# A change to a kernel

A Trainium2 kernel in raw Bass. Each change is traced through the code before it is run; then its result is given, and at the end why.

## The inputs

From the reference program:

~~~python
D_MODEL = 1024
BATCH = 1
SEQ = 2048
DEPTH = 2
BLOCK = 128
MLA_HEADS = 6
MLA_Q_RANK = 192
MLA_KV_RANK = 128
MLA_NOPE = 64
MLA_ROPE = 32
MLA_V = 64
DIFF_HEADS = 4
DIFF_QK = 32
DIFF_V = 64
SWA_HEADS = 6
SWA_KV_HEADS = 2
SWA_DIM = 64
WINDOW = 128
W_MLA = MLA_HEADS * MLA_V
W_DIFF = DIFF_HEADS * DIFF_V
W_SWA = SWA_HEADS * SWA_DIM
D_MIX = W_MLA + W_DIFF + W_SWA
IN_SIZES = (MLA_Q_RANK, MLA_KV_RANK, MLA_ROPE,
            DIFF_HEADS * 2 * DIFF_QK, DIFF_HEADS * 2 * DIFF_QK, W_DIFF,
            W_SWA, SWA_KV_HEADS * SWA_DIM, SWA_KV_HEADS * SWA_DIM,
            D_MIX)
D_IN = sum(IN_SIZES)
REL_BUCKETS = 32
REL_MAX_DIST = 128
BIAS_HEADS = DIFF_HEADS + SWA_HEADS
ROPE_THETA = 10000.0
DEEPNORM_ALPHA = (2 * DEPTH) ** 0.25
DEEPNORM_BETA = (8 * DEPTH) ** -0.25
kernel_name = "hymba_style_mla_diff_swa_encoder"
_drawn_inputs = setup_inputs
def setup_inputs(seed: int = 0) -> dict:
    key = jax.random.key(seed)
    ks = jax.random.split(key, 14)
    f32 = jnp.float32
    nrm = lambda k, shape, sc: jax.random.normal(k, shape, f32) * sc
    return {
        "x": nrm(ks[0], (BATCH, SEQ, D_MODEL), 1.0),
        "w_in": nrm(ks[1], (DEPTH, D_MODEL, D_IN), D_MODEL ** -0.5),
        "mla_q_norm": 1.0 + nrm(ks[2], (DEPTH, MLA_Q_RANK), 0.02),
        "mla_kv_norm": 1.0 + nrm(ks[3], (DEPTH, MLA_KV_RANK), 0.02),
        "mla_w_uq": nrm(ks[4], (DEPTH, MLA_Q_RANK, MLA_HEADS * (MLA_NOPE + MLA_ROPE)), MLA_Q_RANK ** -0.5),
        "mla_w_ukv": nrm(ks[5], (DEPTH, MLA_KV_RANK, MLA_HEADS * (MLA_NOPE + MLA_V)), MLA_KV_RANK ** -0.5),
        "diff_lambda": nrm(ks[6], (DEPTH, 4, DIFF_QK), 0.1),
        "diff_subln": 1.0 + nrm(ks[7], (DEPTH, DIFF_V), 0.02),
        "swa_sink": nrm(ks[8], (DEPTH, SWA_HEADS), 0.5),
        "rel_bias": nrm(ks[9], (REL_BUCKETS, BIAS_HEADS), 0.3),
        "w_out": nrm(ks[10], (DEPTH, D_MIX, D_MODEL), DEEPNORM_BETA * D_MIX ** -0.5),
        "ln_g": 1.0 + nrm(ks[11], (DEPTH, D_MODEL), 0.02),
        "ln_b": nrm(ks[12], (DEPTH, D_MODEL), 0.02),
    }
def setup_inputs(seed=0):
    import zlib
    import numpy as np
    out = dict(_drawn_inputs(seed))
    spreads = {}
    factors = {'mla_q_norm': 8.0,
     'mla_kv_norm': 8.0,
     'mla_w_uq': 3.834,
     'mla_w_ukv': 3.647,
     'diff_lambda': 8.0,
     'diff_subln': 8.0,
     'swa_sink': 64.0,
     'rel_bias': 4.791}
    for name, (base, spread) in spreads.items():
        noise = np.random.default_rng([zlib.crc32(name.encode()), seed]).standard_normal(out[name].shape)
        drawn = base * np.exp(spread * noise) if base else spread * noise
        out[name] = __import__('jax').numpy.asarray(drawn.astype(out[name].dtype))
    for name, factor in factors.items():
        out[name] = (out[name] * factor).astype(out[name].dtype)
    return out
~~~

## The kernel

This version passes the check below. Parts that the changes do not touch are left out, as marked.

~~~python
import math
from contextlib import ExitStack
import numpy as np
import concourse.bass as bass
from concourse import mybir
ALU = mybir.AluOpType
ACT = mybir.ActivationFunctionType
F32 = mybir.dt.float32
F32R = mybir.dt.float32r
AX = mybir.AxisListType
ds = bass.ds
DEPTH = 2
SEQ = 2048
D = 1024
P = 128
KD = D // P
NB = SEQ // P
CH = 512
NCH = SEQ // CH
MLA_HEADS, Q_RANK, KV_RANK, NOPE, ROPE, DV = 6, 192, 128, 64, 32, 64
DIFF_HEADS, DIFF_QK = 4, 32
SWA_HEADS, SWA_KV, SWA_DIM, WINDOW = 6, 2, 64, 128
GRP = SWA_HEADS // SWA_KV
D_MIX = (MLA_HEADS + DIFF_HEADS + SWA_HEADS) * DV
REL_BUCKETS, REL_MAX_DIST = 32, 128
BIAS_HEADS = DIFF_HEADS + SWA_HEADS
# ... lines 27 to 31 left out
T_CQ, T_CQ_KR, T_CKV, T_V, T_GATE, T_DQ, T_DK, T_SQ, T_SK = 0, 1, 2, 3, 6, 14, 16, 18, 21
N_RAW, N_SPLIT = 14, 8
N_TILES = N_RAW + N_SPLIT
V_HEADS = MLA_HEADS + DIFF_HEADS + SWA_KV
# ... lines 36 to 38 left out
def build(nc, x, w_in, q_norm, kv_norm, w_uq, w_uk, w_uv, lam_vecs, subln, sink, rel_bias,
          w_out, ln_g, ln_b, c_ident, c_rope, c_onehot, c_window, c_sides, c_blocks, c_rows,
          c_pairs, out):
    dram = lambda name, shape: nc.dram_tensor(name, shape, F32).ap()
# ... lines 43 to 46 left out
    raw_d = dram("raw_d", (N_RAW, P, SEQ))
    split_d = dram("split_d", (2, N_SPLIT * P, SEQ))
    mq_d = dram("mq_d", (MLA_HEADS, 2, NOPE + ROPE, SEQ))
    mk_d = dram("mk_d", (MLA_HEADS, 2, NOPE, SEQ))
    kr_d = dram("kr_d", (2, ROPE, SEQ))
    v_d = dram("v_d", (V_HEADS, P, NB, DV))
    o_d = dram("o_d", (D_MIX, SEQ))
    x1_d = dram("x1_d", (SEQ, D))
    with ExitStack() as top:
        ident = top.enter_context(nc.sbuf_tensor("ident", [P, P], F32))
        ident_r = top.enter_context(nc.sbuf_tensor("ident_r", [P, P], F32R))
        ones = top.enter_context(nc.sbuf_tensor("ones", [P, P], F32))
        psum = top.enter_context(nc.psum_tensor("psum", [P, 8, 512], F32))
# ... lines 60 to 62 left out
        for layer in range(DEPTH):
# ... lines 64 to 74 left out
def stage(shared, name):
# ... lines 76 to 78 left out
    def sem(n):
        used.append(nc.alloc_semaphore(f"{name}_{n}"))
        return used[-1]
# ... lines 82 to 85 left out
    sb = lambda n, shape, dt=F32: ctx.enter_context(nc.sbuf_tensor(f"{name}_{n}", shape, dt))
    two = lambda n: [sem(f"{n}{b}") for b in range(2)]
# ... lines 88 to 90 left out
    nc, top, ident, ident_r, ones, psum = shared
    ctx, sb, sem, two = stage(shared, "tab")
# ... lines 93 to 95 left out
        spread = sb("spread", [REL_BUCKETS, BIAS_HEADS, P])
# ... lines 97 to 102 left out
        rows = sb("rows", [32, 2])
# ... lines 104 to 107 left out
        blocks = sb("blocks", [32, SEQ])
# ... lines 109 to 192 left out
def input_projection(shared, layer, x, w_in, raw_d, split_d):
    nc, top, ident, ident_r, ones, psum = shared
    ctx, sb, sem, two = stage(shared, f"in{layer}")
    with ctx:
# ... lines 197 to 199 left out
        w_raw = sb("w_raw", [P, 2, KD, P])
# ... lines 201 to 205 left out
        x_loaded, w_loaded, raw_stored = two("x_loaded"), two("w_loaded"), two("raw_stored")
        hi_stored, lo_stored = sem("hi_stored"), sem("lo_stored")
# ... lines 208 to 216 left out
        with nc.Block() as block:
# ... lines 218 to 270 left out
            def _(pe):
                with pe.Fori(0, NB // 2) as i:
                    for b in range(2):
                        pe.wait_ge(x_loaded[b], i * 16 + 16)
                        pe.wait_ge(x_lo_ready, i * 2 + (b + 1))
                        for k in range(KD):
                            last = nc.tensor.transpose(psum[:, 2 * b + k // 4, k % 4 * P:(k % 4 + 1) * P],
                                                       x_rows[:, b, k * P:(k + 1) * P], ident[:, :])
                        last.then_inc(x_turned, 1)
                pe.wait_ge(x_lo_ready, NB + 2)
                with pe.Fori(0, N_TILES // 2) as i:
                    for b in range(2):
# ... lines 283 to 285 left out
                        for k in range(KD):
                            for n, (w, xt) in enumerate(((w_hi, x_hi), (w_hi, x_lo), (w_lo, x_hi))):
                                for c in range(NCH):
                                    last = nc.tensor.matmul(psum[:, 4 * b + c, :], w[:, b, k, :],
                                                            xt[:, k, c * CH:(c + 1) * CH],
                                                            start=(k == 0 and n == 0), stop=(k == KD - 1 and n == 2))
                        last.then_inc(h_psum, 1)
            @block.scalar
            def _(act):
# ... lines 295 to 300 left out
                with act.Fori(0, N_RAW // 2) as i:
                    for b in range(2):
                        act.wait_ge(h_psum, i * 2 + (b + 3))
                        act.wait_ge(raw_stored[b], i * 16 + 16)
                        nc.scalar.activation(h_raw[:, b, 0:half], banks(b, 0, 2), ACT.Copy).then_inc(act_out, 1)
                with act.Fori(0, N_SPLIT // 2) as i:
                    for b in range(2):
                        act.wait_ge(h_psum, i * 2 + (N_RAW + b + 3))
                        act.wait_ge(hi_stored, i * 32 + (16 * b + 16))
                        act.wait_ge(dve_out, i * 2 + (N_RAW + b + 2))
                        nc.scalar.activation(h_hi[:, :], banks(b, 0, 4), ACT.Copy).then_inc(act_out, 1)
            @block.vector
            def _(dve):
# ... lines 314 to 317 left out
                dve.sem_inc(hi_stored, 16)
                dve.sem_inc(lo_stored, 16)
                with dve.Fori(0, NB // 2) as i:
                    for b in range(2):
                        dve.wait_ge(x_hi_ready, i * 2 + (b + 1))
                        at = ds(i * (2 * P) + b * P, P)
                        nc.vector.tensor_tensor(x_lo[:, :, at], turned(b), x_hi[:, :, at], ALU.subtract
                                                ).then_inc(x_lo_ready, 1)
                with dve.Fori(0, N_RAW // 2) as i:
                    for b in range(2):
                        dve.wait_ge(h_psum, i * 2 + (b + 3))
                        dve.wait_ge(raw_stored[b], i * 16 + 16)
                        nc.vector.tensor_copy(h_raw[:, b, half:SEQ], banks(b, 2, 4)).then_inc(dve_out, 1)
                with dve.Fori(0, N_SPLIT // 2) as i:
                    for b in range(2):
                        dve.wait_ge(act_out, i * 2 + (N_RAW + b + 3))
                        dve.wait_ge(lo_stored, i * 32 + (16 * b + 16))
                        nc.vector.tensor_tensor(h_lo[:, :], banks(b, 0, 4), h_hi[:, :], ALU.subtract
                                                ).then_inc(dve_out, 1)
def latent_projection(shared, layer, raw_d, q_norm, kv_norm, w_uq, w_uk, w_uv, c_rope,
# ... lines 338 to 580 stand in the diff
    ctx, sb, sem, two = stage(shared, f"{kind}{layer}")
    mla = kind == "mla"
    M = 1 if mla else 2
    HEADS = MLA_HEADS if mla else DIFF_HEADS
    K = NOPE + ROPE if mla else P
    OPS = 2 if mla else 2
    SCALE = MLA_SCALE if mla else DIFF_SCALE
    V0 = 0 if mla else MLA_HEADS
    STEPS = 2 * NB
    GROUPS = STEPS // 2
    PAIRS = HEADS // 2
    HALF = SEQ // 2
    with ctx:
# ... lines 594 to 601 left out
        diag = sb("diag", [P, 2, 2, P])
# ... lines 603 to 605 left out
        sums = sb("sums", [P, 2, 4])
        loaded, v_loaded, o_stored = two("loaded"), two("v_loaded"), two("o_stored")
        scored, maxed, shifted, exped, summed, inverted, diag_ready = (
            sem(n) for n in ("scored", "maxed", "shifted", "exped", "summed", "inverted", "diag_ready"))
        turn_done, copied, pv_done, odd_out, total_out, o_ready = (
            two("turn_done"), two("copied"), sem("pv_done"), sem("odd_out"), sem("total_out"), sem("o_ready"))
        if not mla:
# ... lines 613 to 616 left out
            lam_loaded, lam_chain, dots_ready, dots_exp, ratio_ready, mixed = (
                sem(n) for n in ("lam_loaded", "lam_chain", "dots_ready", "dots_exp", "ratio_ready", "mixed"))
# ... lines 619 to 621 left out
        with nc.Block() as block:
            @block.sync
            def _(sp):
                def load(head, b):
                    one = lambda ap: ap.rearrange("o r n -> (o r) n")
                    inc = lambda dst, src: sp.dma_start(dst.bitcast(F32), src).then_inc(loaded[b], 16)
# ... lines 628 to 632 left out
                    else:
                        for m in range(2):
                            for r, (pq, pk) in enumerate(((0, 0), (1, 0), (0, 1))):
                                at = slice(r * DIFF_QK, (r + 1) * DIFF_QK)
# ... lines 637 to 667 left out
            def _(pe):
                def scores(i, n, m, half):
                    b, qb = n // NB, n % NB
                    at = slice(qb * P, (qb + 1) * P)
# ... lines 672 to 674 left out
                    if mla:
                        terms = [(q_op[:, b, x_, at], y_) for x_, y_ in ((0, 0), (0, 1), (1, 0))]
                    else:
                        terms = [(q_op[:, b, m, at], m)]
# ... lines 679 to 683 left out
                    for n_, (c, q, k_, cols) in enumerate(ops):
                        first = all(o[0] != c for o in ops[:n_])
                        final = all(o[0] != c for o in ops[n_ + 1:])
                        last = nc.tensor.matmul(psum[:, c, cols], q, k_, start=first, stop=final)
                    last.then_inc(scored, 1)
                def turns(i, n, c):
# ... lines 690 to 695 left out
                    for k in range(4):
                        kb = 4 * c + k
                        last = nc.tensor.transpose(psum[:, 4 + c % 2, k * P:(k + 1) * P],
                                                   probs[:, n % 2, 0, kb * P:(kb + 1) * P], ident[:, :])
                    last.then_inc(turn_done[c % 2], 1)
                def pv(i, g, part):
# ... lines 702 to 708 left out
                    for kb in range(8 * part, 8 * part + 8):
                        e = kb % 2
                        last = nc.tensor.matmul(psum[e * DV:(e + 1) * DV, 6 + g % 2, 0:2 * P], v_op[:, b, kb, :],
# ... lines 712 to 883 left out
    nc, top, ident, ident_r, ones, psum = shared
    ctx, sb, sem, two = stage(shared, f"win{layer}")
# ... lines 886 to 905 left out
        inv = sb("inv", [P, 2, GRP])
# ... lines 907 to 912 left out
        before = [0]
# ... lines 914 to 1045 left out
def output_projection(shared, layer, x, raw_d, o_d, subln, w_out, ln_g, ln_b, c_pairs, dst):
    nc, top, ident, ident_r, ones, psum = shared
    ctx, sb, sem, two = stage(shared, f"out{layer}")
# ... lines 1049 to 1051 left out
    with ctx:
        w_raw = sb("w_raw", [P, 2, D])
# ... lines 1054 to 1060 left out
        pairs = sb("pairs", [P, P])
# ... lines 1062 to 1071 left out
        consts, w_loaded, o_loaded, g_loaded = sem("consts"), two("w_loaded"), sem("o_loaded"), sem("g_loaded")
        x_loaded, y_stored = two("x_loaded"), two("y_stored")
        w_hi_ready, w_lo_ready, const_ready = sem("w_hi_ready"), sem("w_lo_ready"), sem("const_ready")
        sq_ready, sq_psum, rms_ready, root_ready, inv_ready, normed = (
            sem(n) for n in ("sq_ready", "sq_psum", "rms_ready", "root_ready", "inv_ready", "normed"))
# ... lines 1077 to 1082 left out
        with nc.Block() as block:
# ... lines 1084 to 1117 left out
            def _(pe):
                def squares(c):
# ... lines 1120 to 1122 left out
                    for t in range(NT):
                        last = nc.tensor.matmul(psum[:, 6 + t, :], pairs[:, :], sq[:, t, :], start=True, stop=True)
                    last.then_inc(sq_psum, 1)
                squares(0)
                for c in range(NCH):
# ... lines 1128 to 1130 left out
                    for t in range(TB):
# ... lines 1132 to 1134 left out
                        at = slice(t * P, (t + 1) * P)
                        for k in range(KD):
                            for m, (zt, w) in enumerate(((z_hi[:, c % 2], w_hi), (z_hi[:, c % 2], w_lo), (z_lo, w_hi))):
                                for f in range(D // CH):
                                    last = nc.tensor.matmul(psum[:, 2 * (n % 3) + f, :], zt[:, k, at],
# ... lines 1140 to 1179 left out
            def _(dve):
                def gating(c):
# ... lines 1182 to 1193 left out
                    nc.vector.reciprocal(sig[:, :, :], sig[:, :, :]).then_inc(gated, 1)
                    dve.wait_ge(normed, c + 1)
                    nc.vector.tensor_tensor(o_in[:, :, :], o_in[:, :, :], gate[:, :, :], ALU.mult).then_inc(gated, 1)
                    dve.wait_ge(gated, g0 + 3)
                    nc.vector.tensor_tensor(o_in[:, :, :], o_in[:, :, :], sig[:, :, :], ALU.mult).then_inc(gated, 1)
# ... lines 1199 to 1203 left out
                def norm(n):
# ... lines 1205 to 1210 left out
                    nc.vector.scalar_tensor_tensor(res[:, e, :], x_in[:, e, :], ALPHA,
                                                   psum[:, b:b + 2, :].rearrange("p a n -> p (a n)"),
                                                   ALU.mult, ALU.add).then_inc(summed, 1)
                    dve.wait_ge(summed, n + 1)
                    for f in range(2):
                        nc.vector.bn_stats(stats[:, e, f, :], res[:, e, f * CH:(f + 1) * CH]).then_inc(stats_ready, 1)
# ... lines 1217 to 1222 left out
                    nc.vector.tensor_scalar(res[:, e, :], res[:, e, :], moments[:, e, 0:1], rstd[:, e:e + 1],
                                            ALU.subtract, ALU.mult).then_inc(centred, 1)
# ... lines 1225 to 1233 left out
def t5_buckets():
# ... lines 1235 to 1239 left out
    large = exact + (np.log(nf / np.float32(exact)) / np.float32(math.log(REL_MAX_DIST / exact))
                     * np.float32(half - exact)).astype(np.int32)
    return np.where(rel > 0, half, 0) + np.where(n < exact, n, np.minimum(large, half - 1))
def constants():
    f32 = np.float32
    buckets = t5_buckets()
    onehot = (buckets[None, :] == np.arange(REL_BUCKETS)[:, None]).astype(f32)
    pos = np.arange(SEQ, dtype=f32)
    freq = f32(10000.0) ** (-np.arange(ROPE // 2, dtype=f32) / f32(ROPE // 2))
    ang = (pos[:, None] * freq[None, :]).astype(f32).T
    cos, sin = np.cos(ang).astype(f32), np.sin(ang).astype(f32)
    rel = np.arange(3 * P)[None, :] - P - np.arange(P)[:, None]
    kb, qb = np.arange(NB)[:, None], np.arange(SEQ)[None, :] // P
    far = f32(1.0 / DIFF_SCALE)
    left, right = (kb <= qb - 2) * far, (kb >= qb + 2) * far
# ... lines 1255 to 1261 stand in the diff
        "c_blocks": np.tile(kb == qb, (2, 1)).astype(f32),
        "c_rows": np.stack([lo_rows, 1 - 2 * lo_rows], 1).astype(f32),
        "c_pairs": np.kron(np.eye(2), np.ones((DV, DV))).astype(f32),
    }
def projection_columns():
    sizes = (Q_RANK, KV_RANK, ROPE, DIFF_HEADS * 2 * DIFF_QK, DIFF_HEADS * 2 * DIFF_QK, DIFF_HEADS * DV,
             SWA_HEADS * SWA_DIM, SWA_KV * SWA_DIM, SWA_KV * SWA_DIM, D_MIX)
    ends = np.cumsum(sizes)
    cq, ckv, kr, dq, dk, dv, sq, sk, sv, gate = (np.arange(e - s, e) for s, e in zip(sizes, ends))
    swapped = np.concatenate([kr[ROPE // 2:], kr[:ROPE // 2]])
    return np.concatenate([cq, kr, swapped, ckv, dv, sv, gate, dq, dk, sq, sk])
def kernel(**inputs):
    import concourse.bacc as bacc
    from concourse.bass_utils import run_bass_kernel_spmd
    a = {k: np.asarray(v) for k, v in inputs.items()}
    w_in = a["w_in"][:, :, projection_columns()].reshape(DEPTH, KD, P, N_TILES, P)
# ... lines 1278 to 1289 stand in the diff
        "subln": np.concatenate([a["diff_subln"]] * 2, -1).reshape(DEPTH, P, 1),
        "sink": a["swa_sink"],
        "rel_bias": a["rel_bias"],
        "w_out": a["w_out"],
        "ln_g": a["ln_g"],
        "ln_b": a["ln_b"],
    } | constants()
    arrays = {k: np.ascontiguousarray(v) for k, v in arrays.items()}
    nc = bacc.Bacc("TRN2", target_bir_lowering=False, num_devices=1)
    ins = [nc.dram_tensor(f"in_{k}", v.shape, mybir.dt.from_np(v.dtype), kind="ExternalInput").ap()
           for k, v in arrays.items()]
    out = nc.dram_tensor("out", (SEQ, D), F32, kind="ExternalOutput").ap()
# ... lines 1302 to 1304 left out
~~~

## The check

Each version is built for the chip and then run in the instruction-level simulator with its race detector on. The run must end, and the outputs must be finite and agree with the reference within bounds. A version can fail by a data race, a semaphore race, a deadlock, NaN or inf, wrong values, a read of memory that it has not written, or a refusal by the build. The simulator fills memory that was never written with NaN and refuses most reads of bytes that still belong to an earlier tile.

## Change 1, to the kernel above

~~~diff
--- before.py
+++ after.py
@@ -338,243 +338,280 @@
                       mq_d, mk_d, kr_d, v_d):
     nc, top, ident, ident_r, ones, psum = shared
     ctx, sb, sem, two = stage(shared, f"lat{layer}")
-    QW = NOPE + 2 * ROPE
-    R0, R1 = NOPE, NOPE + ROPE
+    QW = MLA_HEADS * (NOPE + 2 * ROPE)
+    RANK_B = Q_RANK - P
+    NORMS = ((Q_RANK, 1.0 / Q_RANK), (KV_RANK, 1.0 / KV_RANK))
+    N_VT = T_GATE - T_V
+    TILES = [(t * P, "q") for t in range(6)] + [(t * P, "k") for t in range(3)]
+    R1, S1, RS2 = 3, 4, 5
+    JOBS = [("kr", None, slice(2 * ROPE, 3 * ROPE))] + [("nope", t, slice(0, P)) for t in range(3)]
+    JOBS += [("rot", None, slice(0, P)), ("rot", None, slice(0, 2 * ROPE))] + [("key", 6 + t, slice(0, P)) for t in range(3)]
+    DVE_OPS = ["kr_a", "kr_b", "lo0", "lo1", "lo2", "lo3", "a0", "b0", "a1", "b1", "lo4", "lo5", "lo6", "lo7", "lo8"]
+    after = {name: n + 1 for n, name in enumerate(DVE_OPS)}
+    freed = ["lo1", "lo2", "lo3", "a0", "b0", "b1", "lo6", "lo7", "lo8"]
     with ctx:
-        c_a = sb("c_a", [P, SEQ])
-        c_b = sb("c_b", [P, SEQ])
-        c_k = sb("c_k", [P, SEQ])
-        sq_a = sb("sq_a", [P, SEQ])
-        sq_b = sb("sq_b", [P, SEQ])
-        rms = sb("rms", [P, 2, SEQ])
-        rope = sb("rope", [P, SEQ])
+        c = sb("c", [P, 3, SEQ])
+        vt = sb("vt", [P, SEQ])
+        squares = sb("squares", [P, 2, SEQ])
+        cos = sb("cos", [P, SEQ])
+        sin = sb("sin", [P, SEQ])
         gains = sb("gains", [P, 3])
+        means = sb("means", [P, 2 * NB])
+        powers = sb("powers", [P, 2 * NB])
+        inv = sb("inv", [P, 2 * NB])
+        diag = sb("diag", [P, 2, 4, P])
         hi = sb("hi", [P, 3, SEQ], F32R)
         lo = sb("lo", [P, 3, SEQ], F32R)
-        wq_raw = sb("wq_raw", [P, 2, MLA_HEADS * QW])
-        wq_hi = sb("wq_hi", [P, 2, MLA_HEADS * QW], F32R)
-        wq_lo = sb("wq_lo", [P, 2, MLA_HEADS * QW], F32R)
-        wk_raw = sb("wk_raw", [P, 2, MLA_HEADS * DV])
+        w_raw = sb("w_raw", [P, 2, QW])
+        wq_hi = sb("wq_hi", [P, 2, QW], F32R)
+        wq_lo = sb("wq_lo", [P, 2, QW], F32R)
         wk_hi = sb("wk_hi", [P, 2, MLA_HEADS * DV], F32R)
         wk_lo = sb("wk_lo", [P, 2, MLA_HEADS * DV], F32R)
-        out_hi = sb("out_hi", [P, SEQ], F32R)
-        out_lo = sb("out_lo", [P, SEQ], F32R)
-        rot_a = sb("rot_a", [R1, SEQ])
-        rot_b = sb("rot_b", [R1, SEQ])
-        c_loaded, w_loaded, vt_loaded = sem("c_loaded"), sem("w_loaded"), sem("vt_loaded")
-        w_ready, sq_ready, norm_psum, rms_ready, root_ready = (
-            sem(n) for n in ("w_ready", "sq_ready", "norm_psum", "rms_ready", "root_ready"))
-        inv_ready, normed, hi_ready, lo_ready = (sem(n) for n in ("inv_ready", "normed", "hi_ready", "lo_ready"))
-        proj, nope_hi, nope_lo, rot_ab, rotated, rot_hi, rot_lo = (
-            sem(n) for n in ("proj", "nope_hi", "nope_lo", "rot_ab", "rotated", "rot_hi", "rot_lo"))
-        hi_stored, lo_stored, v_psum, v_out, v_stored = (
-            sem(n) for n in ("hi_stored", "lo_stored", "v_psum", "v_out", "v_stored"))
-        v_mla = sb("v_mla", [P, MLA_HEADS, NB, DV])
+        out_hi = sb("out_hi", [P, 2, SEQ], F32R)
+        out_lo = sb("out_lo", [P, 2, SEQ], F32R)
         v_turned = sb("v_turned", [P, 2, NB, DV])
-        rows_q = (P, Q_RANK - P)
-        pairs = MLA_HEADS // 2
-        N_VT = T_GATE - T_V
-        flat = lambda n, m, r=slice(0, P): psum[r, n:m, :].rearrange("p a n -> p (a n)")
+        rot_a, rot_b = squares[:, 0, :], squares[:, 1, :]
+        v_mla = c[:, :, :].rearrange("p a (u b d) -> p (a u) b d", u=2, d=DV)
+        rot2_a, rot2_b = vt[:, :], v_turned[:, :, :, :].rearrange("p h b d -> p (h b d)")
+        c_loaded, w_loaded, wk_loaded, vt_loaded = sem("c_loaded"), sem("w_loaded"), sem("wk_loaded"), sem("vt_loaded")
+        wq_ready, wk_ready, powers_set, sq_ready, sums, means_ready, inv_ready, diag_ready, spread = (
+            sem(n) for n in ("wq_ready", "wk_ready", "powers_set", "sq_ready", "sums", "means_ready",
+                             "inv_ready", "diag_ready", "spread"))
+        normed, hi_ready, lo_ready, proj, act_hi, dve_done, rotated = (
+            sem(n) for n in ("normed", "hi_ready", "lo_ready", "proj", "act_hi", "dve_done", "rotated"))
+        out_stored, v_psum, v_out, v_stored = two("out_stored"), sem("v_psum"), sem("v_out"), sem("v_stored")
+        flat = lambda t, r=slice(0, P): psum[r, 4 * (t % 2):4 * (t % 2) + 4, :].rearrange("p a n -> p (a n)")
+        c_rows = (slice(0, P), slice(0, RANK_B), slice(0, P))
+        def stores(j):
+            kind, tile, rows = JOBS[j]
+            if kind == "kr":
+                return [(lambda p: kr_d[p], rows)]
+            if kind == "nope":
+                return [(lambda p, h=2 * tile + u: mq_d[h, p, 0:NOPE], slice(u * NOPE, (u + 1) * NOPE)) for u in range(2)]
+            if kind == "key":
+                return [(lambda p, h=2 * (tile - 6) + u: mk_d[h, p], slice(u * NOPE, (u + 1) * NOPE)) for u in range(2)]
+            first = 0 if rows.stop == P else 4
+            return [(lambda p, h=first + u: mq_d[h, p, NOPE:], slice(u * ROPE, (u + 1) * ROPE))
+                    for u in range(rows.stop // ROPE)]
+        stored_after = [[0, 0]]
+        for j in range(len(JOBS)):
+            now = list(stored_after[-1])
+            now[j % 2] += 32 * len(stores(j))
+            stored_after.append(now)
         with nc.Block() as block:
             @block.sync
             def _(sp):
-                for dst, src in ((c_a[:, :], raw_d[T_CQ]), (c_b[:, :], raw_d[T_CQ_KR]), (c_k[:, :], raw_d[T_CKV]),
-                                 (rope[R0:P, :], c_rope), (gains[:, 0:1], q_norm[layer, 0:P, :]),
-                                 (gains[0:rows_q[1], 1:2], q_norm[layer, P:Q_RANK, :]),
+                sp.dma_start(vt[:, :], raw_d[T_V]).then_inc(vt_loaded, 16)
+                for dst, src in ((c[:, 0, :], raw_d[T_CQ]), (c[:, 1, :], raw_d[T_CQ_KR]), (c[:, 2, :], raw_d[T_CKV]),
+                                 (cos[:, :], c_rope[0]), (sin[:, :], c_rope[1]), (gains[:, 0:1], q_norm[layer, 0:P, :]),
+                                 (gains[0:RANK_B, 1:2], q_norm[layer, P:Q_RANK, :]),
                                  (gains[:, 2:3], kv_norm[layer])):
                     sp.dma_start(dst, src).then_inc(c_loaded, 16)
-                for dst, src in ((wq_raw[:, 0, :], w_uq[layer, 0:P, :]),
-                                 (wq_raw[0:rows_q[1], 1, :], w_uq[layer, P:Q_RANK, :]),
-                                 (wk_raw[:, 0, :], w_uk[layer]), (wk_raw[:, 1, :], w_uv[layer])):
-                    sp.dma_start(dst, src).then_inc(w_loaded, 16)
-                sp.wait_ge(rot_hi, 1)
-                sp.dma_start(kr_d[0], out_hi[R0:R1, :].bitcast(F32)).then_inc(hi_stored, 16)
-                sp.wait_ge(rot_lo, 1)
-                sp.dma_start(kr_d[1], out_lo[R0:R1, :].bitcast(F32)).then_inc(lo_stored, 16)
-                for h in range(MLA_HEADS):
-                    sp.wait_ge(nope_hi, h + 1)
-                    sp.wait_ge(rot_hi, h + 2)
-                    sp.dma_start(mq_d[h, 0], out_hi[0:R1, :].bitcast(F32)
-                                 ).then_inc(hi_stored, 16)
-                    sp.wait_ge(nope_lo, h + 1)
-                    sp.wait_ge(rot_lo, h + 2)
-                    sp.dma_start(mq_d[h, 1], out_lo[0:R1, :].bitcast(F32)
-                                 ).then_inc(lo_stored, 16)
-                for j in range(pairs):
-                    sp.wait_ge(nope_hi, MLA_HEADS + j + 1)
-                    for u in range(2):
-                        sp.dma_start(mk_d[2 * j + u, 0], out_hi[u * NOPE:(u + 1) * NOPE, :].bitcast(F32)
-                                     ).then_inc(hi_stored, 16)
-                    sp.wait_ge(nope_lo, MLA_HEADS + j + 1)
-                    for u in range(2):
-                        sp.dma_start(mk_d[2 * j + u, 1], out_lo[u * NOPE:(u + 1) * NOPE, :].bitcast(F32)
-                                     ).then_inc(lo_stored, 16)
-                sp.wait_ge(hi_stored, 16 * (1 + MLA_HEADS + 2 * pairs))
-                sp.wait_ge(lo_stored, 16 * (1 + MLA_HEADS + 2 * pairs))
-                sp.wait_ge(v_out, NB)
-                sp.dma_start(v_d[0:MLA_HEADS].rearrange("h p b d -> p h (b d)"),
-                             v_mla[:, :, :, :].rearrange("p h b d -> p h (b d)")).then_inc(v_stored, 16)
+                sp.dma_start(w_raw[:, 0, :], w_uq[layer, 0:P, :]).then_inc(w_loaded, 16)
+                sp.dma_start(w_raw[0:RANK_B, 1, :], w_uq[layer, P:Q_RANK, :]).then_inc(w_loaded, 16)
+                sp.wait_ge(wq_ready, 4)
+                sp.dma_start(w_raw[:, 0, 0:MLA_HEADS * DV], w_uk[layer]).then_inc(wk_loaded, 16)
+                sp.dma_start(w_raw[:, 1, 0:MLA_HEADS * DV], w_uv[layer]).then_inc(wk_loaded, 16)
                 for t in range(N_VT):
-                    sp.dma_start(sq_a[:, :], raw_d[T_V + t]).then_inc(vt_loaded, 16)
-                    sp.wait_ge(v_out, NB + 4 * (t + 1))
+                    sp.wait_ge(v_out, 4 * (t + 1))
                     h = MLA_HEADS + 2 * t
                     sp.dma_start(v_d[h:h + 2].rearrange("h p b d -> p h (b d)"),
                                  v_turned[:, :, :, :].rearrange("p h b d -> p h (b d)")).then_inc(v_stored, 16)
-                    sp.wait_ge(v_stored, 16 * (t + 2))
+                    if t + 1 < N_VT:
+                        sp.dma_start(vt[:, :], raw_d[T_V + t + 1]).then_inc(vt_loaded, 16)
+                for j in range(len(JOBS)):
+                    sp.wait_ge(act_hi, j + 1)
+                    for dst, rows in stores(j):
+                        sp.dma_start(dst(0), out_hi[rows, j % 2, :].bitcast(F32)).then_inc(out_stored[j % 2], 16)
+                    sp.wait_ge(dve_done, after[f"lo{j}"])
+                    for dst, rows in stores(j):
+                        sp.dma_start(dst(1), out_lo[rows, j % 2, :].bitcast(F32)).then_inc(out_stored[j % 2], 16)
+                sp.wait_ge(v_out, 4 * N_VT + NB)
+                sp.dma_start(v_d[0:MLA_HEADS].rearrange("h p b d -> p h (b d)"),
+                             v_mla.rearrange("p h b d -> p h (b d)")).then_inc(v_stored, 16)
+                sp.wait_ge(v_stored, 16 * (N_VT + 1))
+                for b in range(2):
+                    sp.wait_ge(out_stored[b], stored_after[-1][b])
             @block.gpsimd
             def _(pool):
-                pool.wait_ge(w_loaded, 64)
-                for n, (w, h_, l_, rows) in enumerate((
-                        (wq_raw[:, 0], wq_hi[:, 0], wq_lo[:, 0], P),
-                        (wq_raw[:, 1], wq_hi[:, 1], wq_lo[:, 1], rows_q[1]),
-                        (wk_raw[:, :], wk_hi[:, :], wk_lo[:, :], P))):
-                    nc.gpsimd.tensor_copy(h_[0:rows], w[0:rows]).then_inc(w_ready, 1)
-                    pool.wait_ge(w_ready, 2 * n + 1)
-                    nc.gpsimd.tensor_tensor(l_[0:rows], w[0:rows], h_[0:rows], ALU.subtract).then_inc(w_ready, 1)
-                pool.wait_ge(w_ready, 6)
-                with pool.Fori(0, MLA_HEADS + 1) as h:
-                    pool.wait_ge(rot_ab, 2 * h + 2)
-                    nc.gpsimd.tensor_tensor(rot_a[R0:R1, :], rot_a[R0:R1, :], rot_b[R0:R1, :], ALU.add
-                                            ).then_inc(rotated, 1)
-                    pool.wait_ge(rot_hi, h + 1)
-                    nc.gpsimd.tensor_tensor(out_lo[R0:R1, :], rot_a[R0:R1, :], out_hi[R0:R1, :], ALU.subtract
-                                            ).then_inc(rot_lo, 1)
+                nc.gpsimd.memset(powers[:, :], -0.5).then_inc(powers_set, 1)
+                pool.wait_ge(w_loaded, 32)
+                for n, rows in enumerate((P, RANK_B)):
+                    nc.gpsimd.tensor_copy(wq_hi[0:rows, n], w_raw[0:rows, n]).then_inc(wq_ready, 1)
+                    pool.wait_ge(wq_ready, 2 * n + 1)
+                    nc.gpsimd.tensor_tensor(wq_lo[0:rows, n], w_raw[0:rows, n], wq_hi[0:rows, n], ALU.subtract
+                                            ).then_inc(wq_ready, 1)
+                    if n == 0:
+                        pool.wait_ge(wq_ready, 2)
+                        pool.wait_ge(powers_set, 1)
+                        pool.wait_ge(means_ready, 2)
+                        nc.gpsimd.tensor_tensor(inv[:, :], means[:, :], powers[:, :], ALU.pow).then_inc(inv_ready, 1)
+                        pool.wait_ge(inv_ready, 1)
+                pool.wait_ge(wq_ready, 4)
+                pool.wait_ge(wk_loaded, 32)
+                nc.gpsimd.tensor_copy(wk_hi[:, :], w_raw[:, :, 0:MLA_HEADS * DV]).then_inc(wk_ready, 1)
+                pool.wait_ge(wk_ready, 1)
+                nc.gpsimd.tensor_tensor(wk_lo[:, :], w_raw[:, :, 0:MLA_HEADS * DV], wk_hi[:, :], ALU.subtract
+                                        ).then_inc(wk_ready, 1)
+                pool.wait_ge(wk_ready, 2)
+                for n, (ab, rows) in enumerate((("kr_b", JOBS[0][2]), ("b0", JOBS[4][2]), ("b1", JOBS[5][2]))):
+                    pool.wait_ge(dve_done, after[ab])
+                    target = rot_a if n != 2 else rot2_a
+                    other = rot_b if n != 2 else rot2_b
+                    nc.gpsimd.tensor_tensor(target[rows], target[rows], other[rows], ALU.add).then_inc(rotated, 1)
+                    pool.wait_ge(rotated, n + 1)
             @block.tensor
             def _(pe):
+                def turn_values(t):
+                    pe.wait_ge(vt_loaded, 16 * (t + 1))
+                    for q in range(4):
+                        n = 4 * t + q
+                        if n >= 2:
+                            pe.wait_ge(v_out, n - 1)
+                        for b in range(4):
+                            last = nc.tensor.transpose(psum[:, n % 2, b * P:(b + 1) * P],
+                                                       vt[:, (4 * q + b) * P:(4 * q + b + 1) * P], ident[:, :])
+                        last.then_inc(v_psum, 1)
+                turn_values(0)
                 pe.wait_ge(sq_ready, 2)
-                for c in range(NCH):
-                    at = slice(c * CH, (c + 1) * CH)
-                    nc.tensor.matmul(psum[:, c, :], ones[:, :], sq_a[:, at], start=True, stop=False)
-                    last = nc.tensor.matmul(psum[:, c, :], ones[0:rows_q[1], :], sq_b[0:rows_q[1], at],
+                for b in range(NB):
+                    at = slice(b * P, (b + 1) * P)
+                    nc.tensor.matmul(psum[:, 2, b:b + 1], squares[:, 0, at], ones[:, 0:1], start=True, stop=False)
+                    last = nc.tensor.matmul(psum[:, 2, b:b + 1], squares[0:RANK_B, 1, at], ones[0:RANK_B, 0:1],
                                             start=False, stop=True)
-                last.then_inc(norm_psum, 1)
+                last.then_inc(sums, 1)
                 pe.wait_ge(sq_ready, 3)
-                for c in range(NCH):
-                    last = nc.tensor.matmul(psum[:, 4 + c, :], ones[:, :], sq_a[:, c * CH:(c + 1) * CH],
+                for b in range(NB):
+                    last = nc.tensor.matmul(psum[:, 3, b:b + 1], squares[:, 0, b * P:(b + 1) * P], ones[:, 0:1],
                                             start=True, stop=True)
-                last.then_inc(norm_psum, 1)
-                pe.wait_ge(w_ready, 6)
-                pe.wait_ge(lo_ready, 3)
-                def project(bank, w_h, w_l, blocks):
-                    terms = [(w, xt, b) for b in blocks for w, xt in ((w_h, hi), (w_h, lo), (w_l, hi))]
-                    for n, (w, xt, (b, wb, rows)) in enumerate(terms):
-                        for c in range(NCH):
-                            last = nc.tensor.matmul(psum[:, bank + c, :], w(wb, rows),
-                                                    xt[0:rows, b, c * CH:(c + 1) * CH],
+                last.then_inc(sums, 1)
+                turn_values(1)
+                turn_values(2)
+                for n in range(2 * NB // 4):
+                    pe.wait_ge(diag_ready, 4 * (n + 1))
+                    if n >= 4:
+                        pe.wait_ge(normed, 2)
+                    last = nc.tensor.matmul(psum[:, 4 + n % 4, :], ones[:, :],
+                                            diag[:, n % 2].rearrange("p a n -> p (a n)"), start=True, stop=True)
+                    last.then_inc(spread, 1)
+                for t, (col, kind) in enumerate(TILES):
+                    pe.wait_ge(lo_ready, 2 if kind == "q" else 3)
+                    if t == 1:
+                        pe.wait_ge(normed, 3)
+                    if kind == "q":
+                        pe.wait_ge(wq_ready, 4)
+                        w_h, w_l, blocks = wq_hi, wq_lo, ((0, 0, P), (1, 1, RANK_B))
+                    else:
+                        pe.wait_ge(wk_ready, 2)
+                        w_h, w_l, blocks = wk_hi, wk_lo, ((2, 0, P),)
+                    if t == 0:
+                        pe.wait_ge(v_out, 4 * N_VT)
+                    if t >= 2:
+                        pe.wait_ge(dve_done, after[freed[t - 2]])
+                    terms = [(w, x_, b) for b in blocks for w, x_ in ((w_h, hi), (w_h, lo), (w_l, hi))]
+                    for n, (w, x_, (b, wb, rows)) in enumerate(terms):
+                        for k in range(NCH):
+                            last = nc.tensor.matmul(psum[:, 4 * (t % 2) + k, :], w[0:rows, wb, col:col + P],
+                                                    x_[0:rows, b, k * CH:(k + 1) * CH],
                                                     start=(n == 0), stop=(n == len(terms) - 1))
-                    return last
-                for h in range(MLA_HEADS):
-                    if h >= 2:
-                        pe.wait_ge(nope_lo, h - 1)
-                        pe.wait_ge(rot_ab, 2 * h)
-                    cols = slice(h * QW, (h + 1) * QW)
-                    project(4 * (h % 2), lambda b, r: wq_hi[0:r, b, cols], lambda b, r: wq_lo[0:r, b, cols],
-                            ((0, 0, P), (1, 1, rows_q[1]))).then_inc(proj, 1)
-                for j in range(pairs):
-                    pe.wait_ge(nope_lo, MLA_HEADS + j - 1)
-                    if j < 2:
-                        pe.wait_ge(rot_ab, 2 * (MLA_HEADS + j))
-                    cols = slice(j * 2 * NOPE, (j + 1) * 2 * NOPE)
-                    project(4 * (j % 2), lambda b, r: wk_hi[0:r, 0, cols], lambda b, r: wk_lo[0:r, 0, cols],
-                            ((2, 0, P),)).then_inc(proj, 1)
+                    last.then_inc(proj, 1)
                 for b in range(NB):
-                    if b == 0:
-                        pe.wait_ge(nope_lo, MLA_HEADS + pairs)
-                    if b >= 2:
-                        pe.wait_ge(v_out, b - 1)
+                    pe.wait_ge(dve_done, after["lo7"]) if b < 4 else pe.wait_ge(v_out, 4 * N_VT + b - 3)
                     at = slice(b * P, (b + 1) * P)
-                    for n, (xt, w) in enumerate(((hi, wk_hi), (lo, wk_hi), (hi, wk_lo))):
-                        last = nc.tensor.matmul(psum[:, b % 2, 0:MLA_HEADS * DV], xt[:, 2, at], w[:, 1, :],
+                    for n, (x_, w) in enumerate(((hi, wk_hi), (lo, wk_hi), (hi, wk_lo))):
+                        last = nc.tensor.matmul(psum[:, 4 + b % 4, 0:MLA_HEADS * DV], x_[:, 2, at], w[:, 1, :],
                                                 start=(n == 0), stop=(n == 2))
                     last.then_inc(v_psum, 1)
-                for t in range(N_VT):
-                    pe.wait_ge(vt_loaded, 16 * (t + 1))
-                    for q in range(4):
-                        n = NB + 4 * t + q
-                        pe.wait_ge(v_out, n - 1)
-                        for b in range(4):
-                            last = nc.tensor.transpose(psum[:, n % 2, b * P:(b + 1) * P],
-                                                       sq_a[:, (4 * q + b) * P:(4 * q + b + 1) * P], ident[:, :])
-                        last.then_inc(v_psum, 1)
             @block.scalar
             def _(act):
-                act.wait_ge(c_loaded, 16 * 7)
-                nc.scalar.activation(sq_a[:, :], c_a[:, :], ACT.Square).then_inc(sq_ready, 1)
-                nc.scalar.activation(sq_b[0:rows_q[1], :], c_b[0:rows_q[1], :], ACT.Square).then_inc(sq_ready, 1)
-                act.wait_ge(norm_psum, 1)
-                nc.scalar.activation(sq_a[:, :], c_k[:, :], ACT.Square).then_inc(sq_ready, 1)
-                act.wait_ge(rms_ready, 2)
-                nc.scalar.activation(rms[:, :, :], rms[:, :, :], ACT.Sqrt).then_inc(root_ready, 1)
-                for n, (c, rows) in enumerate(((c_a, P), (c_b, rows_q[1]), (c_k, P))):
+                def copy_values(t):
+                    if t >= 1:
+                        act.wait_ge(v_stored, 16 * t)
+                    for q in range(4):
+                        n = 4 * t + q
+                        act.wait_ge(v_psum, n + 1)
+                        nc.scalar.activation(v_turned[:, :, 4 * q:4 * q + 4, :], psum[:, n % 2, :].rearrange(
+                            "p (b h d) -> p h b d", b=4, d=DV), ACT.Copy).then_inc(v_out, 1)
+                act.wait_ge(c_loaded, 16 * 8)
+                for n in range(2):
+                    nc.scalar.activation(squares[c_rows[n], n, :], c[c_rows[n], n, :], ACT.Square).then_inc(sq_ready, 1)
+                act.wait_ge(sums, 1)
+                nc.scalar.activation(squares[:, 0, :], c[:, 2, :], ACT.Square).then_inc(sq_ready, 1)
+                for t in range(N_VT):
+                    copy_values(t)
+                for n in range(3):
                     act.wait_ge(normed, n + 1)
-                    nc.scalar.activation(hi[0:rows, n, :], c[0:rows, :], ACT.Copy).then_inc(hi_ready, 1)
-                act.wait_ge(rotated, 1)
-                nc.scalar.activation(out_hi[R0:R1, :], rot_a[R0:R1, :], ACT.Copy).then_inc(rot_hi, 1)
-                for h in range(MLA_HEADS):
-                    act.wait_ge(proj, h + 1)
-                    act.wait_ge(hi_stored, 16 * (h + 1))
-                    if h >= 1:
-                        act.wait_ge(nope_lo, h)
-                    bank = 4 * (h % 2)
-                    nc.scalar.activation(out_hi[0:NOPE, :], flat(bank, bank + 4, slice(0, NOPE)), ACT.Copy
-                                         ).then_inc(nope_hi, 1)
-                    act.wait_ge(rotated, h + 2)
-                    act.wait_ge(rot_lo, h + 1)
-                    nc.scalar.activation(out_hi[R0:R1, :], rot_a[R0:R1, :], ACT.Copy).then_inc(rot_hi, 1)
-                for j in range(pairs):
-                    act.wait_ge(proj, MLA_HEADS + j + 1)
-                    act.wait_ge(hi_stored, 16 * (1 + MLA_HEADS + 2 * j))
-                    act.wait_ge(nope_lo, MLA_HEADS + j)
-                    act.wait_ge(rot_lo, MLA_HEADS + 1)
-                    bank = 4 * (j % 2)
-                    nc.scalar.activation(out_hi[:, :], flat(bank, bank + 4), ACT.Copy).then_inc(nope_hi, 1)
+                    nc.scalar.activation(hi[c_rows[n], n, :], c[c_rows[n], n, :], ACT.Copy).then_inc(hi_ready, 1)
+                rot_n = 0
+                for j, (kind, tile, rows) in enumerate(JOBS):
+                    if j >= 2:
+                        act.wait_ge(out_stored[j % 2], stored_after[j - 1][j % 2])
+                    if tile is None:
+                        rot_n += 1
+                        act.wait_ge(rotated, rot_n)
+                        src = (rot_a if rot_n != 3 else rot2_a)[rows]
+                    else:
+                        act.wait_ge(proj, tile + 1)
+                        src = flat(tile, rows)
+                    nc.scalar.activation(out_hi[rows, j % 2, :], src, ACT.Copy).then_inc(act_hi, 1)
                 for b in range(NB):
-                    act.wait_ge(v_psum, b + 1)
-                    nc.scalar.activation(v_mla[:, :, b, :], psum[:, b % 2, 0:MLA_HEADS * DV].rearrange(
+                    n = 4 * N_VT + b
+                    act.wait_ge(v_psum, n + 1)
+                    nc.scalar.activation(v_mla[:, :, b, :], psum[:, 4 + b % 4, 0:MLA_HEADS * DV].rearrange(
                         "p (h d) -> p h d", d=DV), ACT.Copy).then_inc(v_out, 1)
-                for n in range(NB, NB + 4 * N_VT):
-                    t, q = (n - NB) // 4, n % 4
-                    act.wait_ge(v_psum, n + 1)
-                    if q == 0 and t >= 1:
-                        act.wait_ge(v_stored, 16 * (t + 1))
-                    nc.scalar.activation(v_turned[:, :, 4 * q:4 * q + 4, :], psum[:, n % 2, :].rearrange(
-                        "p (b h d) -> p h b d", b=4, d=DV), ACT.Copy).then_inc(v_out, 1)
             @block.vector
             def _(dve):
-                for n, rank in enumerate((Q_RANK, KV_RANK)):
-                    dve.wait_ge(norm_psum, n + 1)
-                    nc.vector.tensor_scalar(rms[:, n, :], flat(4 * n, 4 * n + 4), 1.0 / rank, 1e-6, ALU.mult, ALU.add
-                                            ).then_inc(rms_ready, 1)
-                dve.wait_ge(root_ready, 1)
-                nc.vector.reciprocal(rms[:, :, :], rms[:, :, :]).then_inc(inv_ready, 1)
+                for n, (rank, over) in enumerate(NORMS):
+                    dve.wait_ge(sums, n + 1)
+                    nc.vector.tensor_scalar(means[:, n * NB:(n + 1) * NB], psum[:, 2 + n, 0:NB], over, 1e-6,
+                                            ALU.mult, ALU.add).then_inc(means_ready, 1)
                 dve.wait_ge(inv_ready, 1)
-                for n, (c, rows) in enumerate(((c_a, P), (c_b, rows_q[1]), (c_k, P))):
-                    nc.vector.scalar_tensor_tensor(c[0:rows, :], c[0:rows, :], gains[0:rows, n:n + 1],
-                                                   rms[0:rows, n // 2, :], ALU.mult, ALU.mult).then_inc(normed, 1)
-                for n, (c, rows) in enumerate(((c_a, P), (c_b, rows_q[1]), (c_k, P))):
+                def diags(first):
+                    for n in range(first, first + NB):
+                        if n >= 8 and n % 4 == 0:
+                            dve.wait_ge(spread, n // 4 - 1)
+                        nc.vector.tensor_scalar(diag[:, n // 4 % 2, n % 4, :], ident[:, :], inv[:, n:n + 1], None,
+                                                ALU.mult).then_inc(diag_ready, 1)
+                def apply(n):
+                    nc.vector.scalar_tensor_tensor(c[c_rows[n], n, :], psum[c_rows[n], 4:8, :].rearrange(
+                        "p a n -> p (a n)"), gains[c_rows[n], n:n + 1], c[c_rows[n], n, :], ALU.mult, ALU.mult
+                        ).then_inc(normed, 1)
+                def split(n):
                     dve.wait_ge(hi_ready, n + 1)
-                    nc.vector.tensor_tensor(lo[0:rows, n, :], c[0:rows, :], hi[0:rows, n, :], ALU.subtract
-                                            ).then_inc(lo_ready, 1)
-                nc.vector.tensor_tensor(rot_a[R0:R1, :], c_b[R0:R1, :], rope[R0:R1, :], ALU.mult).then_inc(rot_ab, 1)
-                nc.vector.tensor_tensor(rot_b[R0:R1, :], c_b[R1:P, :], rope[R1:P, :], ALU.mult).then_inc(rot_ab, 1)
-                for h in range(MLA_HEADS):
-                    bank = 4 * (h % 2)
-                    dve.wait_ge(nope_hi, h + 1)
-                    dve.wait_ge(lo_stored, 16 * (h + 1))
-                    nc.vector.tensor_tensor(out_lo[0:NOPE, :], flat(bank, bank + 4, slice(0, NOPE)),
-                                            out_hi[0:NOPE, :], ALU.subtract).then_inc(nope_lo, 1)
-                    dve.wait_ge(rot_lo, h + 1)
-                    nc.vector.tensor_tensor(rot_a[R0:R1, :], flat(bank, bank + 4, slice(R0, R1)), rope[R0:R1, :],
-                                            ALU.mult).then_inc(rot_ab, 1)
-                    nc.vector.tensor_tensor(rot_b[R0:R1, :], flat(bank, bank + 4, slice(R1, P)), rope[R1:P, :],
-                                            ALU.mult).then_inc(rot_ab, 1)
-                for j in range(pairs):
-                    bank = 4 * (j % 2)
-                    dve.wait_ge(nope_hi, MLA_HEADS + j + 1)
-                    dve.wait_ge(lo_stored, 16 * (1 + MLA_HEADS + 2 * j))
-                    dve.wait_ge(rot_lo, MLA_HEADS + 1)
-                    nc.vector.tensor_tensor(out_lo[:, :], flat(bank, bank + 4), out_hi[:, :], ALU.subtract
-                                            ).then_inc(nope_lo, 1)
+                    nc.vector.tensor_tensor(lo[c_rows[n], n, :], c[c_rows[n], n, :], hi[c_rows[n], n, :],
+                                            ALU.subtract).then_inc(lo_ready, 1)
+                diags(0)
+                dve.wait_ge(spread, NB // 4)
+                apply(0)
+                apply(1)
+                diags(NB)
+                split(0)
+                split(1)
+                dve.wait_ge(spread, 2 * NB // 4)
+                apply(2)
+                kr = JOBS[0][2]
+                partner = slice(kr.stop, kr.stop + ROPE)
+                nc.vector.tensor_tensor(rot_a[kr], c[kr, 1, :], cos[kr, :], ALU.mult).then_inc(dve_done, 1)
+                nc.vector.tensor_tensor(rot_b[kr], c[partner, 1, :], sin[partner, :], ALU.mult).then_inc(dve_done, 1)
+                split(2)
+                def job_lo(j):
+                    kind, tile, rows = JOBS[j]
+                    dve.wait_ge(act_hi, j + 1)
+                    src = flat(tile, rows) if tile is not None else (rot2_a if j == 5 else rot_a)[rows]
+                    nc.vector.tensor_tensor(out_lo[rows, j % 2, :], src, out_hi[rows, j % 2, :], ALU.subtract
+                                            ).then_inc(dve_done, 1)
+                for j in range(4):
+                    job_lo(j)
+                dve.wait_ge(proj, R1 + 1)
+                nc.vector.tensor_tensor(rot_a[:, :], flat(R1), cos[:, :], ALU.mult).then_inc(dve_done, 1)
+                dve.wait_ge(proj, S1 + 1)
+                nc.vector.tensor_tensor(rot_b[:, :], flat(S1), sin[:, :], ALU.mult).then_inc(dve_done, 1)
+                dve.wait_ge(proj, RS2 + 1)
+                low, high = JOBS[5][2], slice(2 * ROPE, P)
+                nc.vector.tensor_tensor(rot2_a[low], flat(RS2, low), cos[low, :], ALU.mult).then_inc(dve_done, 1)
+                nc.vector.tensor_tensor(rot2_b[low], flat(RS2, high), sin[high, :], ALU.mult).then_inc(dve_done, 1)
+                for j in range(4, len(JOBS)):
+                    job_lo(j)
 def full_attention(shared, layer, kind, lam_vecs, mq_d, mk_d, kr_d, split_d, v_d, band_d, side_d,
                    block_d, o_d):
     nc, top, ident, ident_r, ones, psum = shared
@@ -1255,7 +1292,7 @@
     lo_rows = (np.arange(2 * NB) >= NB).astype(f32)
     return {
         "c_ident": np.eye(P, dtype=f32),
-        "c_rope": np.concatenate([cos, cos, -sin, sin]),
+        "c_rope": np.stack([np.tile(cos, (2 * P // ROPE, 1)), np.tile(np.concatenate([-sin, sin]), (P // ROPE, 1))]),
         "c_onehot": onehot,
         "c_window": np.where(np.abs(rel) <= WINDOW, 0.0, MASKED).astype(f32),
         "c_sides": np.stack([np.tile(left, (2, 1)), np.tile(right, (2, 1))], 1).astype(f32),
@@ -1278,12 +1315,15 @@
     w_uq = a["mla_w_uq"].reshape(DEPTH, Q_RANK, MLA_HEADS, NOPE + ROPE)
     w_ukv = a["mla_w_ukv"].reshape(DEPTH, KV_RANK, MLA_HEADS, NOPE + DV)
     r = NOPE + ROPE // 2
+    partner = np.concatenate([w_uq[..., r:], w_uq[..., NOPE:r]], -1)
+    flat = lambda w: w.reshape(DEPTH, w.shape[1], -1)
     arrays = {
         "x": a["x"].reshape(SEQ, D),
         "w_in": w_in.transpose(0, 3, 2, 1, 4).reshape(DEPTH, N_TILES, P, KD * P),
         "q_norm": a["mla_q_norm"].reshape(DEPTH, Q_RANK, 1),
         "kv_norm": a["mla_kv_norm"].reshape(DEPTH, KV_RANK, 1),
-        "w_uq": np.concatenate([w_uq, w_uq[..., r:], w_uq[..., NOPE:r]], -1).reshape(DEPTH, Q_RANK, -1),
+        "w_uq": np.concatenate([flat(w_uq[..., :NOPE]), flat(w_uq[:, :, 0:4, NOPE:]), flat(partner[:, :, 0:4]),
+                                flat(w_uq[:, :, 4:, NOPE:]), flat(partner[:, :, 4:])], -1),
         "w_uk": w_ukv[..., :NOPE].reshape(DEPTH, KV_RANK, -1),
         "w_uv": w_ukv[..., NOPE:].reshape(DEPTH, KV_RANK, -1),
         "lam_vecs": a["diff_lambda"],
~~~

### Trace

1. The diff, hunk by hunk.
 - Setup of `latent_projection`: `c` [P,3,SEQ] replaces three tensors. New are `vt`, `squares`, `cos`, `sin`, `means`, `powers`, `inv`, `diag`, two-slot `out_hi`/`out_lo`, and aliases `rot_a`, `rot_b`, `v_mla`, `rot2_a`, `rot2_b`. Semaphores are renamed; `JOBS`, `DVE_OPS` and `stores` are added.
 - sync: `vt` is loaded first, then eight `c_loaded` loads, weights, V tiles, the job stores and the `v_mla` store.
 - gpsimd: weight splits, the `pow` into `inv`, three rotary adds.
 - tensor: `turn_values` (banks 0 and 1), row sums (banks 2 and 3), `spread` (banks 4 to 7), nine projections, the V matmuls.
 - scalar: squares, `copy_values`, `hi` copies, job copies, `v_mla`.
 - vector: means, `diags`, `apply`, `split`, rotary products, low parts.
 - Host: `c_rope` becomes [2,128,SEQ]; the `w_uq` columns are regrouped.

2. Space. `c`, `hi` and `lo` take 24576 bytes per partition each. `squares`, `out_hi` and `out_lo` take 16384 each. `vt`, `cos`, `sin` and `v_turned` take 8192 each. The weights take 3 × 6144 + 2 × 3072, and `diag` takes 4096. With the small tensors and the identities this is about 182 KiB, against roughly 208 KiB usable by the Trainium skill (SBUF page). It fits with room.

3. Load counts. The `c_loaded` loop has three `c`, two tables and three `gains` entries, 8 in all, and `act.wait_ge(c_loaded, 16 * 8)` agrees. `N_VT = T_GATE - T_V` = 6 - 3 = 3, so `v_out` runs to 12 for the turned tiles and 28 with `v_mla`, matching `4 * N_VT + NB`.

4. Row sums. `psum[:, 2, b:b + 1]` gets a start and a stop matmul for each b before the next b starts. A later start clears only the bank's bits, and the earlier columns are finished and keep their data. Bank 3 holds one-matmul groups. The values come out right, and `means` reads `psum[:, 2 + n, 0:NB]` after `sums`.

5. How does PE reach the first `sums` increment? Its block begins with `turn_values(0)`. The wait `vt_loaded` 16 is met by the first sync DMA. Then, by q:
 - n = 0: no `v_out` wait, four transposes into bank 0, `v_psum` = 1.
 - n = 1: no `v_out` wait, bank 1, `v_psum` = 2.
 - n = 2: `if n >= 2: pe.wait_ge(v_out, n - 1)` asks for `v_out` >= 1.
 - n = 3: asks for `v_out` >= 2.
 Only after these come `pe.wait_ge(sq_ready, 2)` and the sums with `last.then_inc(sums, 1)`.

6. Who raises `v_out` to 1? The incrementing instructions are in `copy_values` and in the final `v_mla` loop, both on the scalar engine. The scalar block in order:
 - `act.wait_ge(c_loaded, 16 * 8)`, met.
 - two `ACT.Square` activations, `sq_ready` = 2.
 - `act.wait_ge(sums, 1)`.
 - the third square, `sq_ready` = 3.
 - `for t in range(N_VT): copy_values(t)`, whose first copy would make `v_out` = 1.
 So the first `v_out` increment stands behind `sums` >= 1.

7. Can another path break this circle? `sums` is incremented only in the tensor block, at two places, both after `turn_values(0)`. `v_out` is touched by neither vector nor gpsimd; sync only waits on it, with `sp.wait_ge(v_out, 4)` first. Both semaphores are fresh from `sem(...)`, and the block has no `sem_inc` that seeds them, unlike `hi_stored` in the input projection. Deeper queues do not help, since each engine takes its own waits in program order. At this point PE holds `v_psum` = 2 and waits for `v_out` >= 1, while ACT holds `sq_ready` = 2 and waits for `sums` >= 1. Neither value can move.

8. The others at that moment: vector waits on `sums` 1 and cannot make `means_ready`; gpsimd finishes the first weight part, then waits for `means_ready` 2; sync waits in `sp.wait_ge(wq_ready, 4)`, since only `wq_ready` = 2 is reached. All five engines stand still in layer 0.

9. Later places, briefly. Key rotation uses `c[partner, 1, :]` and `sin[partner, :]`, both at partition 96, with 32 rows each. `sin` repeats `[-sin, sin]` every 32 rows, so row 96 starts a period, and the swapped half has the right sign. Both SBUF inputs share a quadrant. The operands are legal.

10. `v_mla` lies over `c`. Its first write follows `v_psum`, whose matmul follows `dve_done` at `after["lo7"]` = 14, after `split(2)` and the key rotation on the in-order Vector queue. The last `c` readers are closed by that wait.

11. `rot2_b` lies over `v_turned`. The last V store, t = 2, reads `v_turned` and would bring `v_stored` to 48. The DVE write `rot2_b[low]` waits for `proj` 6 and has passed `act_hi` 4, but nothing before it waits for `v_stored` 48. Could the store still be reading? The waits on `out_stored` behind `act_hi` 4 belong to later DMAs of the same queue. The Trainium skill (DMA page) says full completions are not FIFO per issuing engine, though within one engine's queue a later completion implies earlier reads are over. This stays a possible race, and it lies far beyond the point of step 7.

12. Early writes before the stall: banks 0 and 1 hold transposes, nothing else touches them, and `squares` is written only on ACT from loaded `c`. `w_raw` is read after `w_loaded` 32, and its second slice only in rows 0:64, which are the loaded ones. No earlier fault appears.

13. Weighing. The circle PE on `v_out`, ACT on `sums` is certain on every schedule and comes near the start of layer 0's latent stage. The possible race on `v_turned` is never reached. The forecast is a run that stops with every engine waiting.

Verdict before the run: it deadlocks (chance of passing: 2 in 100).

### Result

The version deadlocked.

~~~text
DeadlockException: Deadlock detected!
simulate(): machine quiescent with 60 timeline(s) still parked — deadlock:
  core 0 I-1392: parked on SemWait { wait: SyncWait { sync_type: semaphore, id: 108, ant_name: Some("lat0_sums"), wait_mode: sem_ge_imm, wait_value: Some(1), wait_reg: None }, receive_overhead_ns: 8 }
[cut]
~~~

## Trying a fix

Steps 5 to 7 found this fault: semaphore 108, `lat0_sums`, parked below 1, is the `sums` wait of ACT in that circle; the message's other parked timelines are cut. ACT must run `copy_values(0)` before that wait. Step 11's `v_turned` hazard also needs a `v_stored` wait.

~~~diff
--- before.py
+++ after.py
@@ -536,7 +536,8 @@
                 for n in range(2):
                     nc.scalar.activation(squares[c_rows[n], n, :], c[c_rows[n], n, :], ACT.Square).then_inc(sq_ready, 1)
+                copy_values(0)
                 act.wait_ge(sums, 1)
                 nc.scalar.activation(squares[:, 0, :], c[:, 2, :], ACT.Square).then_inc(sq_ready, 1)
-                for t in range(N_VT):
+                for t in range(1, N_VT):
                     copy_values(t)
                 for n in range(3):
@@ -610,4 +611,5 @@
                 low, high = JOBS[5][2], slice(2 * ROPE, P)
                 nc.vector.tensor_tensor(rot2_a[low], flat(RS2, low), cos[low, :], ALU.mult).then_inc(dve_done, 1)
+                dve.wait_ge(v_stored, 16 * N_VT)
                 nc.vector.tensor_tensor(rot2_b[low], flat(RS2, high), sin[high, :], ALU.mult).then_inc(dve_done, 1)
                 for j in range(4, len(JOBS)):
~~~

PE's waits for `v_out` 1 and 2 are now met before ACT needs `sums`, so both row sums, `means_ready` and `wq_ready` 4 follow. The new Vector wait needs 48, which three stores supply; the fourth store depends on `lo7` and so comes after it. No buffer grows. The counts of `proj`, `dve_done` and `out_stored` close on recount. What remains is a fault hidden beyond the stall, such as a value error or the Pool `pow`. Chance of passing: 82 in 100.

The patched version passed the check.

The pass confirms that the run ends once `copy_values(0)` precedes the `sums` wait; the patched version was not run on a chip. The patch cures the stall. The `v_stored` wait was not tested alone, so the run does not bear out the try's statement that step 11's hazard needs it. Within one queue of one DMA engine, a later packet's write comes after an earlier packet's read. The job stores that ACT waits for before `act_hi` 3 and 4 are issued after the last V store on the same queue. If they use every engine that the V store uses, the write of `rot2_b` is ordered after the V store's reads without the added wait; across engines nothing is ordered. The cause gives the message's `sums` wait to ACT, but the message names no engine, and `dve.wait_ge(sums, n + 1)` also waits for 1. ACT's third square now follows the tile 0 copies. Moving `turn_values(0)` behind PE's first `sums` increment would also do.

## Why change 1 failed

The deciding rule comes from the code: each engine passes its own waits in program order, and each of the two increments stands behind its own engine's wait for the other. By the same order a chip would hang too (not run). The debugging page of the Trainium skill lists unsatisfiable semaphore waits as a cause of hangs. Before the change PE began with the norm sums, and its value transposes came last.

The trace in hindsight. The forecast was right, and steps 5 to 7 decided it. Step 2's sizes recount to about 182 KiB, and step 10's 14 for `lo7` is right. Step 7's remark that nothing seeds the semaphores leans slightly on the left-out lines of `stage`; the deadlock supports it. Step 11's doubt about `rot2_b` over `v_turned` is not settled by the failing run, which stops earlier, nor by the pass: the patched version has `dve.wait_ge(v_stored, 16 * N_VT)` before that write. The order without this wait was not run past the stall, so whether it would be reported as a race is open.

To carry over. When a change moves a loop with a slot-reuse wait earlier in one engine's block, find the increment that meets that wait. Then check that nothing before that increment waits, directly or through another engine, for something the first engine issues only after its own wait.
